# Later placement of the SSD decay preparation (transposes, exponentials, decay spread) among the first SSD projection tiles on PE, ACT and DVE

A Trainium2 kernel in raw Bass, reviewed for correctness before it was run.

## The reference

~~~python
import jax, jax.numpy as jnp
from jax import lax
import numpy as np
import math
D_MODEL = 2048
BATCH = 1
SEQ = 512
DEPTH = 1
MIX_W = D_MODEL
ATT_W = MIX_W // 2
HEAD_DIM = 128
N_ATT_HEADS = ATT_W // HEAD_DIM
CONV_W = MIX_W // 4
CONV_TAPS = 3
POOL_W = MIX_W - ATT_W - CONV_W
POOL_WINDOWS = (2, 4, 8, 16)
POOL_GROUP = POOL_W // len(POOL_WINDOWS)
Q_BLOCK = 128
LN_EPS = 1e-5
DEEPNORM_ALPHA = (2 * DEPTH) ** 0.25
DEEPNORM_BETA = (8 * DEPTH) ** -0.25
IN_WIDTHS = (ATT_W, ATT_W, ATT_W, ATT_W, N_ATT_HEADS,
             CONV_W, CONV_W, CONV_W, CONV_W, POOL_W, POOL_W)
IN_W = sum(IN_WIDTHS)
IN_SPLITS = tuple(sum(IN_WIDTHS[:i + 1]) for i in range(len(IN_WIDTHS) - 1))
def layer_norm(x, g, b):
    x32 = x.astype(jnp.float32)
    mu = jnp.mean(x32, axis=-1, keepdims=True)
    var = jnp.mean(jnp.square(x32 - mu), axis=-1, keepdims=True)
    return ((x32 - mu) * lax.rsqrt(var + LN_EPS) * g + b).astype(x.dtype)
def forgetting_attention(q, k, v, fg_logit, b_f):
    b, s, h, dh = q.shape
    nb = s // Q_BLOCK
    log_f = jax.nn.log_sigmoid(fg_logit.astype(jnp.float32) + b_f.astype(jnp.float32))
    cum = jnp.cumsum(log_f, axis=1)
    cum_k = jnp.transpose(cum, (0, 2, 1))
    q_blocks = q.reshape(b, nb, Q_BLOCK, h, dh).transpose(1, 0, 2, 3, 4)
    c_blocks = cum.reshape(b, nb, Q_BLOCK, h).transpose(1, 0, 3, 2)
    k_pos = jnp.arange(s)
    scale = HEAD_DIM ** -0.5
    def block(args):
        qb, cb, i = args
        logits = jnp.einsum('bqhd,bkhd->bhqk', qb, k).astype(jnp.float32) * scale
        logits = logits + cb[..., None] - cum_k[:, :, None, :]
        q_pos = i * Q_BLOCK + jnp.arange(Q_BLOCK)
        causal = k_pos[None, :] <= q_pos[:, None]
        logits = jnp.where(causal, logits, -jnp.inf)
        p = jax.nn.softmax(logits, axis=-1).astype(v.dtype)
        return jnp.einsum('bhqk,bkhd->bqhd', p, v)
    out = lax.map(block, (q_blocks, c_blocks, jnp.arange(nb)))
    return out.transpose(1, 0, 2, 3, 4).reshape(b, s, h * dh)
def short_conv_mixer(gate_b, gate_c, h, conv_w):
    s = h.shape[1]
    u = gate_c * h
    up = jnp.pad(u, ((0, 0), (CONV_TAPS - 1, 0), (0, 0)))
    y = conv_w[0] * up[:, 0:s]
    for j in range(1, CONV_TAPS):
        y = y + conv_w[j] * up[:, j:j + s]
    return gate_b * y
def multiscale_pool_mixer(u, pool_w, pool_scale):
    s = u.shape[1]
    u32 = u.astype(jnp.float32)
    cs = jnp.pad(jnp.cumsum(u32, axis=1), ((0, 0), (1, 0), (0, 0)))
    t1 = jnp.arange(1, s + 1, dtype=jnp.float32)
    outs = []
    for g, w in enumerate(POOL_WINDOWS):
        sl = slice(g * POOL_GROUP, (g + 1) * POOL_GROUP)
        csg = cs[:, :, sl]
        lagged = jnp.pad(csg[:, :s - w + 1], ((0, 0), (w - 1, 0), (0, 0)))
        count = jnp.minimum(t1, float(w))
        mean = (csg[:, 1:] - lagged) / count[None, :, None]
        z = (mean - u32[:, :, sl]).astype(u.dtype)
        outs.append(jnp.einsum('bsc,cd->bsd', z, pool_w[g]))
    return jnp.concatenate(outs, axis=-1) * pool_scale
def first_inputs(seed: int = 0) -> dict:
    key = jax.random.key(seed)
    ks = jax.random.split(key, 10)
    x = jax.random.normal(ks[0], (BATCH, SEQ, D_MODEL), jnp.float32)
    w_in = jax.random.normal(ks[1], (DEPTH, D_MODEL, IN_W), jnp.float32) * D_MODEL ** -0.5
    b_f = jax.random.uniform(ks[2], (DEPTH, N_ATT_HEADS), jnp.float32, 1.0, 4.0)
    conv_w = jax.random.normal(ks[3], (DEPTH, CONV_TAPS, CONV_W), jnp.float32) * CONV_TAPS ** -0.5
    pool_w = jax.random.normal(ks[4], (DEPTH, len(POOL_WINDOWS), POOL_GROUP, POOL_GROUP),
                               jnp.float32) * POOL_GROUP ** -0.5
    pool_scale = 1.0 + 0.1 * jax.random.normal(ks[5], (DEPTH, POOL_W), jnp.float32)
    w_out = jax.random.normal(ks[6], (DEPTH, MIX_W, D_MODEL), jnp.float32) * (
        MIX_W ** -0.5 * DEEPNORM_BETA)
    ln_g = 1.0 + 0.1 * jax.random.normal(ks[7], (DEPTH, D_MODEL), jnp.float32)
    ln_b = 0.02 * jax.random.normal(ks[8], (DEPTH, D_MODEL), jnp.float32)
    return {"x": x, "w_in": w_in, "b_f": b_f, "conv_w": conv_w, "pool_w": pool_w,
            "pool_scale": pool_scale, "w_out": w_out, "ln_g": ln_g, "ln_b": ln_b}
def first_block(x, w_in, b_f, conv_w, pool_w, pool_scale, w_out, ln_g, ln_b):
    b, s, _ = x.shape
    for l in range(DEPTH):
        proj = jnp.einsum('bsd,de->bse', x, w_in[l])
        (q, k, v, g_att, fg, c_b, c_c, c_h, g_conv, p_u, g_pool) = jnp.split(
            proj, IN_SPLITS, axis=-1)
        heads = (b, s, N_ATT_HEADS, HEAD_DIM)
        y_att = forgetting_attention(q.reshape(heads), k.reshape(heads), v.reshape(heads),
                                     fg, b_f[l]) * jax.nn.silu(g_att)
        y_conv = short_conv_mixer(c_b, c_c, c_h, conv_w[l]) * jax.nn.silu(g_conv)
        y_pool = multiscale_pool_mixer(p_u, pool_w[l], pool_scale[l]) * jax.nn.silu(g_pool)
        y = jnp.concatenate([y_att, y_conv, y_pool], axis=-1)
        y = jnp.einsum('bse,ed->bsd', y, w_out[l])
        x = layer_norm(DEEPNORM_ALPHA * x + y, ln_g[l], ln_b[l])
    return x
CHUNK = 64
D_MIX = D_MODEL
ATTN_WIDTH = D_MIX // 2
SSD_WIDTH = D_MIX - ATTN_WIDTH
ATTN_HEAD_DIM = 128
ATTN_Q_HEADS = ATTN_WIDTH // ATTN_HEAD_DIM
ATTN_KV_HEADS = 2
ROPE_THETA = 500000.0
ROPE_PARTIAL_DIV = 4
IDX_HEADS = 16
IDX_HEAD_DIM = 64
IDX_TOPK_MAX = 256
SSD_HEAD_DIM = 64
SSD_HEADS = SSD_WIDTH // SSD_HEAD_DIM
SSD_GROUPS = 4
SSD_HEADS_PER_GROUP = SSD_HEADS // SSD_GROUPS
SSD_STATE = 128
SSD_CONV = 4
SSD_CHUNK = CHUNK
SSD_XBC_WIDTH = SSD_WIDTH + 2 * SSD_GROUPS * SSD_STATE
DEEPNORM_ALPHA_2 = (2.0 * DEPTH) ** 0.25
DEEPNORM_BETA_2 = (8.0 * DEPTH) ** -0.25
RMS_EPS = 1e-5
IN_WIDTHS_2 = (
    ATTN_Q_HEADS * ATTN_HEAD_DIM,
    ATTN_KV_HEADS * ATTN_HEAD_DIM,
    ATTN_KV_HEADS * ATTN_HEAD_DIM,
    ATTN_WIDTH,
    IDX_HEADS * IDX_HEAD_DIM,
    IDX_HEAD_DIM,
    IDX_HEADS,
    SSD_WIDTH,
    SSD_XBC_WIDTH,
    SSD_HEADS,
)
IN_TOTAL = sum(IN_WIDTHS_2)
VALUE_COL = 2
def _split_cols(u, widths):
    out, start = [], 0
    for w in widths:
        out.append(u[..., start:start + w])
        start += w
    return out
def _layer_norm(x, g, b):
    x32 = x.astype(jnp.float32)
    mu = jnp.mean(x32, axis=-1, keepdims=True)
    var = jnp.mean(jnp.square(x32 - mu), axis=-1, keepdims=True)
    y = (x32 - mu) * lax.rsqrt(var + LN_EPS) * g.astype(jnp.float32) + b.astype(jnp.float32)
    return y.astype(x.dtype)
def _rope_partial(t, pos):
    d = t.shape[-1]
    rot = d // ROPE_PARTIAL_DIV
    half = rot // 2
    inv = ROPE_THETA ** (-jnp.arange(half, dtype=jnp.float32) * 2.0 / rot)
    ang = pos[:, None] * inv[None, :]
    cos = jnp.cos(ang)[:, None, :]
    sin = jnp.sin(ang)[:, None, :]
    t32 = t.astype(jnp.float32)
    x1 = t32[..., :half]
    x2 = t32[..., half:rot]
    out = jnp.concatenate([x1 * cos - x2 * sin, x2 * cos + x1 * sin, t32[..., rot:]], axis=-1)
    return out.astype(t.dtype)
def _dsa_attention(q, k, v, q_idx, k_idx, w_idx):
    bsz, seq = q.shape[0], q.shape[1]
    topk = min(IDX_TOPK_MAX, seq // 4)
    rep = ATTN_Q_HEADS // ATTN_KV_HEADS
    scale = ATTN_HEAD_DIM ** -0.5
    key_chunk = jnp.arange(seq) // CHUNK
    k_idx32 = k_idx.astype(jnp.float32)
    gather = jax.vmap(lambda a, ix: a[ix])
    def block(i):
        start = i * Q_BLOCK
        sl = lambda a: lax.dynamic_slice_in_dim(a, start, Q_BLOCK, axis=1)
        qb, qib, wb = sl(q), sl(q_idx), sl(w_idx)
        q_chunk = (start + jnp.arange(Q_BLOCK)) // CHUNK
        logits = jax.nn.relu(jnp.einsum('bqhd,bsd->bqhs', qib.astype(jnp.float32), k_idx32))
        score = jnp.einsum('bqhs,bqh->bqs', logits, wb.astype(jnp.float32))
        admissible = key_chunk[None, :] <= q_chunk[:, None]
        score = jnp.where(admissible[None], score, -jnp.inf)
        _, sel = lax.top_k(score, topk)
        valid = key_chunk[sel] <= q_chunk[None, :, None]
        kg = gather(k, sel)
        vg = gather(v, sel)
        qg = qb.reshape(bsz, Q_BLOCK, ATTN_KV_HEADS, rep, ATTN_HEAD_DIM)
        s = jnp.einsum('bqgrd,bqkgd->bqgrk', qg, kg).astype(jnp.float32) * scale
        s = jnp.where(valid[:, :, None, None, :], s, -jnp.inf)
        p = jax.nn.softmax(s, axis=-1).astype(vg.dtype)
        o = jnp.einsum('bqgrk,bqkgd->bqgrd', p, vg)
        return o.reshape(bsz, Q_BLOCK, ATTN_Q_HEADS * ATTN_HEAD_DIM)
    out = lax.map(block, jnp.arange(seq // Q_BLOCK))
    return out.transpose(1, 0, 2, 3).reshape(bsz, seq, ATTN_Q_HEADS * ATTN_HEAD_DIM)
def _causal_depthwise_conv(u, w, b):
    c = u.shape[-1]
    y = lax.conv_general_dilated(u, w[:, None, :], window_strides=(1,), padding=[(SSD_CONV - 1, 0)],
                                 dimension_numbers=('NWC', 'WIO', 'NWC'), feature_group_count=c)
    return y + b
def _ssd_mixer(xbc, z, dt_raw, conv_w, conv_b, dt_bias, a_log, d_skip, norm_w):
    bsz, seq, _ = xbc.shape
    G, R, P, N, l = SSD_GROUPS, SSD_HEADS_PER_GROUP, SSD_HEAD_DIM, SSD_STATE, SSD_CHUNK
    nc = seq // l
    xbc = jax.nn.silu(_causal_depthwise_conv(xbc, conv_w, conv_b))
    xs, bm, cm = _split_cols(xbc, (SSD_WIDTH, G * N, G * N))
    xs = xs.astype(jnp.float32).reshape(bsz, nc, l, G, R, P)
    bm = bm.astype(jnp.float32).reshape(bsz, nc, l, G, N)
    cm = cm.astype(jnp.float32).reshape(bsz, nc, l, G, N)
    dt = jax.nn.softplus(dt_raw.astype(jnp.float32) + dt_bias.astype(jnp.float32))
    dt = dt.reshape(bsz, nc, l, G, R)
    a = -jnp.exp(a_log.astype(jnp.float32)).reshape(G, R)
    xdt = xs * dt[..., None]
    a_cum = jnp.cumsum(dt * a, axis=2)
    seg = a_cum[:, :, :, None] - a_cum[:, :, None, :]
    tril = jnp.tril(jnp.ones((l, l), dtype=bool))[:, :, None, None]
    lmat = jnp.exp(jnp.where(tril, seg, -jnp.inf))
    cb = jnp.einsum('bclgn,bcsgn->bclsg', cm, bm)
    y_diag = jnp.einsum('bclsg,bclsgr,bcsgrp->bclgrp', cb, lmat, xdt)
    decay = jnp.exp(a_cum[:, :, -1:] - a_cum)
    states = jnp.einsum('bcsgn,bcsgr,bcsgrp->bcgrpn', bm, decay, xdt)
    chunk_decay = jnp.exp(a_cum[:, :, -1])
    def step(h, inp):
        st, dec = inp
        return h * dec[..., None, None] + st, h
    h0 = jnp.zeros((bsz, G, R, P, N), jnp.float32)
    _, prev = lax.scan(step, h0, (jnp.moveaxis(states, 1, 0), jnp.moveaxis(chunk_decay, 1, 0)))
    prev = jnp.moveaxis(prev, 0, 1)
    y_off = jnp.einsum('bclgn,bcgrpn,bclgr->bclgrp', cm, prev, jnp.exp(a_cum))
    y = y_diag + y_off + d_skip.astype(jnp.float32).reshape(G, R)[:, :, None] * xs
    y = y.reshape(bsz, seq, SSD_WIDTH)
    g = (y * jax.nn.silu(z.astype(jnp.float32))).reshape(bsz, seq, G, SSD_WIDTH // G)
    g = g * lax.rsqrt(jnp.mean(jnp.square(g), axis=-1, keepdims=True) + RMS_EPS)
    return (g.reshape(bsz, seq, SSD_WIDTH) * norm_w.astype(jnp.float32)).astype(z.dtype)
def second_inputs(seed: int = 0) -> dict:
    key = jax.random.key(seed)
    ks = jax.random.split(key, 12)
    x = jax.random.normal(ks[0], (BATCH, SEQ, D_MODEL), jnp.float32)
    blk_keys = jax.random.split(ks[1], len(IN_WIDTHS_2))
    blocks = []
    for j, w in enumerate(IN_WIDTHS_2):
        scale = D_MODEL ** -0.5 * (DEEPNORM_BETA_2 if j == VALUE_COL else 1.0)
        blocks.append(jax.random.normal(blk_keys[j], (DEPTH, D_MODEL, w), jnp.float32) * scale)
    w_in = jnp.concatenate(blocks, axis=-1)
    w_out = jax.random.normal(ks[2], (DEPTH, D_MIX, D_MODEL), jnp.float32) * (D_MIX ** -0.5 * DEEPNORM_BETA_2)
    conv_w = jax.random.normal(ks[3], (DEPTH, SSD_CONV, SSD_XBC_WIDTH), jnp.float32) * SSD_CONV ** -0.5
    conv_b = 0.01 * jax.random.normal(ks[4], (DEPTH, SSD_XBC_WIDTH), jnp.float32)
    u = jax.random.uniform(ks[5], (DEPTH, SSD_HEADS), jnp.float32)
    dt0 = jnp.exp(u * (math.log(0.1) - math.log(0.001)) + math.log(0.001))
    dt_bias = dt0 + jnp.log(-jnp.expm1(-dt0))
    a_log = jnp.log(jax.random.uniform(ks[6], (DEPTH, SSD_HEADS), jnp.float32, 1.0, 16.0))
    d_skip = 1.0 + 0.1 * jax.random.normal(ks[7], (DEPTH, SSD_HEADS), jnp.float32)
    ssd_norm_w = 1.0 + 0.1 * jax.random.normal(ks[8], (DEPTH, SSD_WIDTH), jnp.float32)
    ln_g = 1.0 + 0.1 * jax.random.normal(ks[9], (DEPTH, D_MODEL), jnp.float32)
    ln_b = 0.01 * jax.random.normal(ks[10], (DEPTH, D_MODEL), jnp.float32)
    return {"x": x, "w_in": w_in, "w_out": w_out, "conv_w": conv_w, "conv_b": conv_b,
            "dt_bias": dt_bias, "a_log": a_log, "d_skip": d_skip, "ssd_norm_w": ssd_norm_w,
            "ln_g": ln_g, "ln_b": ln_b}
def second_block(x, w_in, w_out, conv_w, conv_b, dt_bias, a_log, d_skip, ssd_norm_w, ln_g, ln_b):
    bsz, seq, _ = x.shape
    pos = jnp.arange(seq, dtype=jnp.float32)
    h = x
    for layer in range(DEPTH):
        u = jnp.einsum('bsd,de->bse', h, w_in[layer])
        q, k, v, z_attn, q_idx, k_idx, w_idx, z_ssd, xbc, dt_raw = _split_cols(u, IN_WIDTHS_2)
        q = _rope_partial(q.reshape(bsz, seq, ATTN_Q_HEADS, ATTN_HEAD_DIM), pos)
        k = _rope_partial(k.reshape(bsz, seq, ATTN_KV_HEADS, ATTN_HEAD_DIM), pos)
        v = v.reshape(bsz, seq, ATTN_KV_HEADS, ATTN_HEAD_DIM)
        q_idx = _rope_partial(q_idx.reshape(bsz, seq, IDX_HEADS, IDX_HEAD_DIM), pos)
        k_idx = _rope_partial(k_idx[:, :, None, :], pos)[:, :, 0, :]
        w_idx = w_idx * (IDX_HEADS ** -0.5 * IDX_HEAD_DIM ** -0.5)
        o_attn = _dsa_attention(q, k, v, q_idx, k_idx, w_idx) * jax.nn.silu(z_attn)
        o_ssd = _ssd_mixer(xbc, z_ssd, dt_raw, conv_w[layer], conv_b[layer], dt_bias[layer],
                           a_log[layer], d_skip[layer], ssd_norm_w[layer])
        mixed = jnp.concatenate([o_attn, o_ssd.astype(o_attn.dtype)], axis=-1)
        sub = jnp.einsum('bse,ed->bsd', mixed, w_out[layer])
        h = _layer_norm(DEEPNORM_ALPHA_2 * h + sub, ln_g[layer], ln_b[layer])
    return h
def setup_inputs(seed=0):
    out = dict(first_inputs(seed))
    for name, value in second_inputs(seed + 1).items():
        if name != "x":
            out[name + "_2"] = value
    return out
def reference(
    x, w_in, b_f, conv_w, pool_w, pool_scale, w_out, ln_g, ln_b, w_in_2, w_out_2, conv_w_2,
    conv_b_2, dt_bias_2, a_log_2, d_skip_2, ssd_norm_w_2, ln_g_2, ln_b_2,
):
    x = first_block(
        x, w_in, b_f, conv_w, pool_w, pool_scale, w_out, ln_g, ln_b,
    )
    return second_block(
        x, w_in_2, w_out_2, conv_w_2, conv_b_2, dt_bias_2, a_log_2, d_skip_2, ssd_norm_w_2,
        ln_g_2, ln_b_2,
    )
_drawn_inputs = setup_inputs
def setup_inputs(seed=0):
    import zlib
    import numpy as np
    out = dict(_drawn_inputs(seed))
    spreads = {}
    factors = {'pool_scale': 4.027, 'conv_b_2': 8.0, 'd_skip_2': 2.692, 'ln_b_2': 5.569}
    for name, (base, spread) in spreads.items():
        noise = np.random.default_rng([zlib.crc32(name.encode()), seed]).standard_normal(out[name].shape)
        drawn = base * np.exp(spread * noise) if base else spread * noise
        out[name] = __import__('jax').numpy.asarray(drawn.astype(out[name].dtype))
    for name, factor in factors.items():
        out[name] = (out[name] * factor).astype(out[name].dtype)
    return out
~~~

## The kernel before

This version passed the check below.

Parts that the change does not touch are left out, as marked.

~~~python
from contextlib import ExitStack, contextmanager
import concourse.bass as bass
from concourse import mybir
import numpy as np
P = 128
S = 512
D = 2048
QB = S // P
KT = D // P
UNIT = 1024
UK = UNIT // P
HEADS = 8
SSD_HEADS = 16
GROUPS = 4
TOPK = min(256, S // 4)
SCALE = float(P) ** -0.5
W_IDX_SCALE = 16 ** -0.5 * 64 ** -0.5
ALPHA = 2.0 ** 0.25
EPS = 1e-5
BIG = 1e30
INADMISSIBLE = -1e38
TAKEN = -3e38
T_HEAD1 = 1
T_CONV = T_HEAD1 + 4 * HEADS
T_POOL = T_CONV + 4 * 4
T_BACK1 = T_POOL + 2 * 4
T_MISC = T_BACK1 + 16
T_SSD = T_MISC + 1
T_IDX = T_SSD + 6 * GROUPS
T_KV = T_IDX + 8
T_HEAD2 = T_KV + 4
T_BACK2 = T_HEAD2 + 2 * HEADS
T_END = T_BACK2 + 16
ROUNDS = T_END // 2
HALF = D // 2
NORM_CUTS = [(0, 1024, D)] * (QB - 1) + [(0, 1024, 1536, D)]
STORED = [16 * QB, 16 * QB + 16 * (2 * QB + 1)]
LAST_ORDER = [6, 4, 7, 5]
ROW_UNITS = [[4, 5, 6, 7], [2, 3, 4, 6, 7, 5]]
BACK_TILES = 16
X_CUTS = [(0, 2), (2, 4), (4, 8), (8, 12), (12, KT)]
PC = {}
NPAR = 0
# ... lines 44 to 67 left out
BACK_ORDER = [list(range(12)) + [15, 14, 13, 12], list(range(4)) + list(range(8, 16)) + list(range(4, 8))]
EARLY = 4
def block_kernel(nc, x_t, x_rows, w_fg, stream, params, pool_w, ln1, ln2, rope_idx, rope_qk, out):
    fp32, fp32r = mybir.dt.float32, mybir.dt.float32r
    ACT, ALU, AX = mybir.ActivationFunctionType, mybir.AluOpType, mybir.AxisListType.X
    MULT, ADD, SUB, MIN, MAX = ALU.mult, ALU.add, ALU.subtract, ALU.min, ALU.max
    h_rows = nc.dram_tensor("h_rows", [S, D], fp32, kind="Internal").ap()
    decay_dram = nc.dram_tensor("decay_dram", [2 * SSD_HEADS, S], fp32, kind="Internal").ap()
    cum_dram = nc.dram_tensor("cum_dram", [HEADS, S], fp32, kind="Internal").ap()
    with ExitStack() as ctx:
        def sb(name, shape, dt=fp32):
            return ctx.enter_context(nc.sbuf_tensor(name, shape, dt))
        def sem(name):
            return ctx.enter_context(nc.semaphore(name))
# ... lines 82 to 107 left out
        par = sb("par", [P, NPAR])
        cumT = sb("cumT", [SSD_HEADS, S])
        cumN = sb("cumN", [P, QB, 16])
        dtN = sb("dtN", [P, QB, 16])
# ... lines 112 to 121 left out
        top8 = sb("top8", [P, QB, 8])
        ea = sb("ea", [SSD_HEADS, 1])
        table_of = sb("table_of", [P, 1])
        late_hi = [nc.alloc_sbuf_tensor_at("late_hi0", [P, UNIT], fp32r, offset=kT_at),
# ... lines 126 to 148 left out
        XBC = [probs, feats]
        Z = [[probsT[:, 0, :], probsT[:, 1, :]], [feats[:, 4, :], feats[:, 5, :]]]
        LB = [rope_q[:, 0, :], rope_q[:, 1, :], vN[:, 0, :, :].rearrange("p j n -> p (j n)"), gate[:, :]]
        EB = [probsT[:, 3, :], qT[:, :], kT[:, 0, :], kT[:, 1, :]]
        SQ = [tmp[:, :], probsT[:, 2, :]]
        QI = [probs[:, 0, :], probs[:, 1, :], probs[:, 2, :], probs[:, 3, :], probsT[:, 0, :], probsT[:, 1, :],
              feats[:, 0, :], feats[:, 1, :]]
        RELU = [[tmp, qT, vT], [gT, probsT[:, 2, :], probsT[:, 3, :]]]
        banks = [ctx.enter_context(nc.psum_tensor(f"bank{i}", [P, S], fp32)) for i in range(8)]
        ACC, B, O, M = banks[0:2], banks[2:6], banks[6], banks[7]
        SETS = [B, [ACC[1], ACC[0], O, M]]
        BACK_SETS = [SETS, SETS[::-1]]
        TURNED = [B, B, [O, M, B[0], B[1]], [B[2], B[3], O, M]]
        SCORES = [[B[1], B[2], B[3]], [B[0], O, M]]
# ... lines 163 to 189 left out
        ln1_loaded = [sem(f"ln1_loaded{db}") for db in range(4)]
        decay_kept, decay_loaded = sem("decay_kept"), [sem(f"decay_loaded{r}") for r in range(4)]
        prep_turn, prep_turned = sem("prep_turn"), sem("prep_turned")
        prep_ready, decay_spread = sem("prep_ready"), sem("decay_spread")
        idx_roped, idx_scored, idx_summed = sem("idx_roped"), sem("idx_scored"), sem("idx_summed")
# ... lines 195 to 199 left out
        MM_STEPS, VEC_STEPS, EXP_STEPS = 10, 13, 6
        block = ctx.enter_context(nc.Block())
        @block.sync
        def _(sp):
# ... lines 204 to 226 left out
            def load_decay(g, of, bufs):
                for r in range(4):
                    row = SSD_HEADS * of + 4 * g + r
                    sp.dma_start(bufs[r], decay_dram[row:row + 1, :].to_broadcast([P, S])).then_inc(decay_loaded[r], 16)
            m0, p0 = tile_at(T_SSD, 6)
            with sp.Fori(2, m0 + 2) as m:
                for s in range(4):
                    load_next(m, s)
            for g in range(GROUPS):
                for u in range(12):
                    if u == 2 * p0:
                        if g:
                            sp.wait_ge(ssd_mm, MM_STEPS * (g - 1) + 9)
                        else:
                            sp.wait_ge(decay_kept, 32)
                        load_decay(g, 0, LB)
                    load_next(m0 + 2 + 3 * g + u // 4, u % 4)
# ... lines 244 to 282 left out
        def _(pe):
# ... lines 284 to 372 left out
            def turn_cum():
                pe.wait_ge(cum_ready, 1)
                for i in range(QB):
                    last = turn(O[:, 8 * i:8 * i + 8], cumT[0:HEADS, P * i:P * i + P])
                last.then_inc(cum_turned, 1)
            project_first()
# ... lines 379 to 471 left out
            SK = BACK_TILES
# ... lines 473 to 478 left out
            project_half(tile_at(T_SSD, 0), 1)
            def prepare():
                pe.wait_ge(prep_turn, 5)
                srcs = [cumT[:, :]] + [bias[0:SSD_HEADS, k, :] for k in range(4)]
                for k, src in enumerate(srcs):
                    for i in range(QB):
# ... lines 485 to 490 left out
            def idx_scores(t):
                pe.wait_ge(idx_roped, t + 1)
                for i in range(1, QB):
                    n = P * (i + 1)
                    if t:
                        pe.wait_ge(relu_done, 6 * (t - 1) + 2 * i)
                    for half in range(2):
                        lanes = slice(64 * half, 64 * half + 64)
                        if t == 0 and SCORES[half][i - 1] is M:
                            pe.wait_ge(ssd_exp, EXP_STEPS * (GROUPS - 1) + 5)
                        mm(SCORES[half][i - 1][:, 0:n], QI[t][lanes, P * i:n], k_idx[lanes, 0:n]).then_inc(idx_scored, 1)
            def ssd_tile(n):
                project(tile_at(T_SSD, n), T_SSD + n - SK - 1)
            def ssd_turn(g):
                xbc = XBC[g % 2]
                pe.wait_ge(silu_done, 4 * g + 4)
                for c in range(QB):
                    chunk = slice(P * c, P * c + P)
                    last = mm(B[0][:, chunk], xbc[:, 0, chunk], xbc[:, 1, chunk])
                last.then_inc(ssd_mm, 1)
                for src, dst in ((0, B[3]), (2, O), (3, M)):
                    if src == 3 and g:
                        pe.wait_ge(ssd_exp, EXP_STEPS * (g - 1) + 5)
                    for c in range(QB):
                        chunk = slice(P * c, P * c + P)
                        last = turn(dst[:, chunk], xbc[:, src, chunk])
                    last.then_inc(ssd_mm, 1)
            def ssd_states(g):
                pe.wait_ge(ssd_vec, VEC_STEPS * g + 3)
                for c in range(QB - 1):
                    dst = (B[3] if c < 2 else O)[:, 256 * (c % 2):256 * (c % 2) + 256]
                    last = mm(dst, vT[:, P * c:P * c + P], states[:, c, :])
                last.then_inc(ssd_mm, 1)
            def ssd_head(g, r):
                pe.wait_ge(ssd_vec, VEC_STEPS * g + 9 + r)
                lanes = slice(64 * (r % 2), 64 * (r % 2) + 64)
                dst, L, E = B[1 + r // 2], LB[r], EB[r]
                for c in range(QB):
                    chunk = slice(P * c, P * c + P)
                    last = mm(dst[lanes, chunk], xdt[:, c, 64 * r:64 * r + 64], L[:, chunk], True, c == 0)
                    if c:
                        last = mm(dst[lanes, chunk], states[:, c, 64 * r:64 * r + 64], E[:, chunk], False, True)
                last.then_inc(ssd_mm, 1)
            def ssd_squares(g):
                pe.wait_ge(ssd_vec, VEC_STEPS * g + 13)
                mm(M[:, :], ones[:, :], SQ[0], True, False)
                mm(M[:, :], ones[:, :], SQ[1], False, True).then_inc(ssd_mm, 1)
            for it in range(GROUPS + 1):
                g = it - 1
                if it:
                    ssd_tile(6 * it)
                if g >= 1:
                    ssd_squares(g - 1)
                if g >= 0:
                    ssd_turn(g)
                ssd_tile(6 * it + 1)
                if g < 0:
                    prepare()
                else:
                    ssd_states(g)
                ssd_tile(6 * it + 2)
                if g < 0:
                    spread_decay()
                ssd_tile(6 * it + 3)
                if g >= 0:
                    ssd_head(g, 0)
                ssd_tile(6 * it + 4)
                if g >= 0:
                    ssd_head(g, 1)
                ssd_tile(6 * it + 5)
                if g >= 0:
                    ssd_head(g, 2)
                    ssd_head(g, 3)
            project(tile_at(T_IDX, 6), T_IDX + 6 - SK - 1)
            ssd_squares(GROUPS - 1)
            project(tile_at(T_IDX, 7), T_IDX + 7 - SK - 1)
            for t in range(8):
                idx_scores(t)
            project(tile_at(T_KV, 0), T_KV - SK - 1)
            for t in range(1, 4):
                project(tile_at(T_KV, t), T_KV + t - SK - 1)
            project(tile_at(T_HEAD2, 0), T_HEAD2 - SK - 1)
            pe.wait_ge(relu_done, 48)
            pe.wait_ge(acc_taken, T_KV + 4 - SK)
            turn_v(O, feats[:, 2, :])
            turn_v(M, feats[:, 3, :])
            project(tile_at(T_HEAD2, 1), T_HEAD2 - SK)
            pe.wait_ge(k_roped, 1)
            pe.wait_ge(v_ready, HEADS + 2)
            def attn_start2(g, h_ready):
                pe.wait_ge(q_roped, h_ready)
                head_scores(g)
            for g, lo_h, hi_h in ((0, 1, 5), (1, 5, 8)):
                with pe.Fori(lo_h, hi_h) as h:
                    a = HEADS + h - 1
                    attn_start2(g, h)
                    project(tile_at(T_HEAD2, 0, h, 2), T_HEAD2 + 2 * h - SK - 1)
                    head_turn(a)
                    project(tile_at(T_HEAD2, 1, h, 2), T_HEAD2 + 2 * h - SK)
                    head_pv(a, g)
            a = 2 * HEADS - 1
            attn_start2(1, 8)
            pe.wait_ge(acc_taken, T_BACK2 - SK)
            pe.wait_ge(feat_done, a + 16)
            project_back(1, T_BACK2, {1: lambda: head_turn(a), 3: lambda: head_pv(a, 1, B[0])}, {})
        @block.scalar
        def _(act):
            step = Steps(act, act_steps)
            def signal(ins, s, value):
                ins.then_inc(s, 1)
                act.wait_ge(s, value)
            def round_first(u, value):
                act.wait_ge(raw_loaded[2 + u], 16)
                signal(nc.scalar.activation(w_hi[:, 2 + u, :], raw[:, 2 + u, :], ACT.Copy), first_hi, value)
            def round_unit(m, s):
                act.wait_ge(unit_used, 4 * m + s - 3)
                act.wait_ge(raw_loaded[s], 16 * m if s < 2 else 16 * (m + 1))
                value = 4 * m - 3 + (LAST_ORDER.index(s + 4) if isinstance(m, int) and m == ROUNDS - 1 else s)
                signal(nc.scalar.activation(w_hi[:, s, :], raw[:, s, :], ACT.Copy), hi_ready, value)
            def round_late(v, n):
# ... lines 611 to 626 left out
            def head_exps(a):
                for i in range(QB):
                    n = P * (i + 1)
                    act.wait_ge(logits_ready, 4 * a + i + 1)
                    signal(nc.scalar.activation(probs[:, i, 0:n], probs[:, i, 0:n], ACT.Exp, bias=nmax[:, i:i + 1],
                                                scale=-1.0, accum_out=rowsum[:, i:i + 1]),
                           probs_ready, 4 * a + i + 1)
# ... lines 634 to 661 left out
            act.wait_ge(fg_turn, 1)
            step(nc.scalar.activation(ls, ls, ACT.Exp))
            signal(nc.scalar.activation(ls, ls, ACT.Ln, bias=1.0), fg_turn, 2)
            for j, dst in enumerate((qT[:, :], kT[:, 0, :], vT[:, :])):
# ... lines 666 to 668 left out
                if j == 1:
                    act.wait_ge(cum_ready, 1)
                    act.dma_start(cum_dram, cumT[0:HEADS, :]).then_inc(cum_stored, 16)
                if j == 2:
                    act.wait_ge(cum_stored, 16)
# ... lines 674 to 679 left out
            take_gate(t, T_HEAD1 + 4)
            load_table(ACT.Exp)
            for h in range(1, HEADS):
                head_exps(h - 1)
# ... lines 684 to 692 left out
                take_gate(t, T_HEAD1 + 4 * h + 4)
                load_table(ACT.Exp)
            head_exps(HEADS - 1)
            load_table(ACT.Silu)
# ... lines 697 to 775 left out
                        act.wait_ge(rest_normed, 2 * r + i + 1)
                        act.dma_start(out[P * r:P * r + P, NORM_CUTS[r][i]:NORM_CUTS[r][i + 1]], norm_part(r, i))\
                            .then_inc(rows_stored, 16)
                def cut_turned(r):
                    for b in range(4):
                        n, bank = 4 * r + b + 1, TURNED[r][b]
                        if b < 2:
                            act.wait_ge(rows_turned, n)
                            for k in range(4):
                                cols, e = bank[:, P * k:P * k + P], 4 * b + k
                                ins = nc.scalar.activation(cols, cols, ACT.Identity,
                                                           bias=par[:, PC["ln1_b"] + e:PC["ln1_b"] + e + 1],
                                                           scale=par[:, PC["ln1_g"] + e:PC["ln1_g"] + e + 1])
                            signal(ins, act_scaled, 2 * r + b + 1)
                        else:
                            act.wait_ge(bank_scaled, 2 * r + b - 1)
                        signal(nc.scalar.activation(
                            planes_hi[:, 4 * b:4 * b + 4, P * r:P * r + P],
                            bank[:, :].rearrange("p (k n) -> p k n", k=4), ACT.Copy), plane_hi, 32 + n)
                def store_z(r):
                    act.wait_ge(rest_scaled, r + 1)
                    act.dma_start(h_rows[P * r:P * r + P, :], row(r)).then_inc(rows_stored, 16)
                if blk == 0:
                    root(0)
                    scale_rows(0, half_row(0, 0))
                    root(1)
                    scale_rows(1, half_row(1, 0))
                    cut_turned(0)
                    root(2)
                    scale_rows(2, half_row(2, 0))
                    turn_round(tile_at(first, 14))
                    cut_turned(1)
                    turn_round(tile_at(first, 15))
                    root(3)
                    scale_rows(3, half_row(3, 0))
                    cut_turned(2)
                    cut_turned(3)
                    for r in range(QB):
                        store_z(r)
                else:
                    for r in range(QB):
                        root(r)
                        if r:
                            store_rows(r - 1)
                    store_rows(QB - 1)
            back_and_norm(0, T_BACK1, x_rows, {EARLY: lambda: turn_round(tile_at(T_POOL, 7))})
            SK = BACK_TILES
            act.wait_ge(planes_ready, 48)
            turn_round(tile_at(T_MISC, 0))
            take(tile_at(T_MISC, 0), gT[:, :], T_MISC - SK + 1)
            R = [bias[0:SSD_HEADS, k, :] for k in range(4)]
            act.wait_ge(prep_turn, 1)
            step(nc.scalar.activation(ea[:, :], par[0:SSD_HEADS, PC["a_log"]:PC["a_log"] + 1], ACT.Exp))
            step(nc.scalar.activation(R[1], R[1], ACT.Exp))
            signal(nc.scalar.activation(R[1], R[1], ACT.Ln, bias=1.0), prep_turn, 2)
            act.wait_ge(prep_turn, 3)
            step(nc.scalar.activation(R[1], R[1], ACT.Exp))
            signal(nc.scalar.activation(R[2], cumT[:, :], ACT.Exp), prep_turn, 4)
            act.dma_start(decay_dram[0:SSD_HEADS, :], cumT[:, :]).then_inc(decay_kept, 16)
            act.dma_start(decay_dram[SSD_HEADS:2 * SSD_HEADS, :], R[2]).then_inc(decay_kept, 16)
            def ssd_silu(it, k):
                act.wait_ge(acc_taken, T_SSD - SK + 6 * it + k + 1)
                xbc = XBC[it % 2][:, k, :]
                signal(nc.scalar.activation(xbc, xbc, ACT.Silu), silu_done, 4 * it + k + 1)
            def ssd_tile(it, k):
                n = 6 * it + k
                m, p = tile_at(T_SSD, n)
                round_unit(m + 1, 2 * p)
                if it < GROUPS and 1 <= k <= 4:
                    ssd_silu(it, k - 1)
                round_unit(m + 1, 2 * p + 1)
                if k == 0 and it >= 2:
                    ssd_root(it - 2)
                if it == GROUPS:
                    if k == 0:
                        act.wait_ge(feat_done, 16 + 2 * (it - 1))
                    take((m, p), QI[k], T_SSD - SK + n + 1)
                elif k >= 4:
                    if it >= 2:
                        act.wait_ge(feat_done, 16 + 2 * (it - 1))
                    if it == 1:
                        act.wait_ge(rows_stored, STORED[0])
                    act.wait_ge(acc_taken, T_SSD - SK + n)
                    take((m, p), Z[it % 2][k - 4], T_SSD - SK + n + 1, ACT.Silu)
            def ssd_exps(g, r):
                act.wait_ge(ssd_vec, VEC_STEPS * g + 5 + r)
                signal(nc.scalar.activation(LB[r], LB[r], ACT.Exp), ssd_exp, EXP_STEPS * g + r + 1)
            def ssd_root(g):
                act.wait_ge(ssd_mm, MM_STEPS * g + 10)
                n = EXP_STEPS * g + 5
                signal(nc.scalar.activation(gT[:, :], M[:, :], ACT.Ln, bias=EPS, scale=1.0 / 256), ssd_exp, n)
                signal(nc.scalar.activation(gT[:, :], gT[:, :], ACT.Exp, scale=-0.5), ssd_exp, n + 1)
            def relu_scores(t):
                for i in range(1, QB):
                    for half in range(2):
                        n = 6 * t + 2 * i - 1 + half
                        act.wait_ge(idx_scored, n)
                        if t:
                            act.wait_ge(idx_summed, n - 6)
                        w = P * (i + 1)
                        signal(nc.scalar.activation(RELU[half][i - 1][:, 0:w], SCORES[half][i - 1][:, 0:w], ACT.Relu),
                               relu_done, n)
            for it in range(GROUPS + 1):
                for k in range(6):
                    ssd_tile(it, k)
                    if it == 1 and k == 0:
                        act.wait_ge(rows_stored, STORED[0])
                        act.dma_start(rope_i, rope_idx).then_inc(rope_i_loaded, 16)
                    if it and k == 2:
                        for r in range(4):
                            ssd_exps(it - 1, r)
            t = tile_at(T_IDX, 6)
            turn_round(t)
            act.dma_start(rope_q[:, :, :], rope_qk).then_inc(rope_q_loaded, 16)
            ssd_root(GROUPS - 1)
            act.wait_ge(feat_done, 16 + 2 * GROUPS)
            take(t, QI[6], T_IDX - SK + 7)
            t = tile_at(T_IDX, 7)
            turn_round(t)
            take(t, QI[7], T_IDX - SK + 8)
            for t in range(8):
                relu_scores(t)
            for k, dst in enumerate((kT[:, 0, :], kT[:, 1, :], feats[:, 2, :], feats[:, 3, :])):
                t = tile_at(T_KV, k)
                turn_round(t)
                take(t, dst, T_KV - SK + k + 1)
            t = tile_at(T_HEAD2, 0)
# ... lines 903 to 911 left out
            take_gate(t, T_HEAD2 - SK + 2)
            load_table(ACT.Exp)
            def head_tiles2(h):
                head_exps(HEADS + h - 1)
# ... lines 916 to 928 left out
                take_gate(t, T_HEAD2 - SK + 2 * h + 2)
                load_table(ACT.Exp)
            with step.loop(1, HEADS - 1, 2) as h:
                head_tiles2(h)
# ... lines 933 to 935 left out
        def _(dve):
            V = nc.vector
# ... lines 938 to 1012 left out
            step(stt(xs, xs, 0.0, ls, MIN, SUB))
            signal(V.tensor_tensor_scan(cumT[0:HEADS, :], probs[0:HEADS, 0, :], xs, 0.0, MULT, ADD), cum_ready, 1)
            dve.wait_ge(cum_turned, 1)
            step(V.tensor_copy(cumN[:, :, 0:HEADS], O[:, 0:32].rearrange("p (i h) -> p i h", i=QB)))
# ... lines 1017 to 1128 left out
                    row_done(2)
                    cut_turned(0)
                    scales(2)
                    scale_rest(2)
                    scale_turned(1)
                    row_done(3)
                    cut_turned(1)
                    scales(3)
                    scale_rest(3)
                    scale_turned(2)
                    cut_turned(2)
                    scale_turned(3)
                    cut_turned(3)
                else:
                    dve.wait_ge(ln_loaded, 32)
                    for r in range(QB):
                        row_done(r)
                        scales(r)
                        norm_rows(r)
            back_and_norm(0, T_BACK1)
            SK = BACK_TILES
            def rope(dst, src, lanes, table, mask, ins_signal, value, scratch):
                waited()
                step(V.stream_shuffle(scratch[0:lanes, :], src[0:lanes, :], mask))
                step(V.tensor_mul(scratch[0:lanes, :], scratch[0:lanes, :], table[0:lanes, 1, :]))
                step(V.tensor_mul(dst[0:lanes, :], src[0:lanes, :], table[0:lanes, 0, :]))
                ins = V.tensor_add(dst[0:lanes, :], dst[0:lanes, :], scratch[0:lanes, :])
                if ins_signal is None:
                    step(ins)
                else:
                    signal(ins, ins_signal, value)
            swap8 = [i + 8 if i < 8 else i - 8 if i < 16 else i for i in range(32)]
            swap16 = [(i + 16) % 32 for i in range(32)]
            R = [bias[0:SSD_HEADS, k, :] for k in range(4)]
            dve.wait_ge(acc_taken, T_MISC - SK + 1)
            step(V.tensor_copy(R[0], gT[64:80, :]))
            step(V.tensor_scalar(R[0], R[0], par[0:SSD_HEADS, PC["dt_bias"]:PC["dt_bias"] + 1], None, ADD))
            signal(stt(R[1], R[0], -1.0, R[0], MULT, MIN), prep_turn, 1)
            step(V.tensor_copy(R[3], gT[96:112, :]))
            step(V.tensor_scalar(R[3], R[3], W_IDX_SCALE, None, MULT))
            step(V.tensor_copy(k_idx[0:64, :], gT[0:64, :]))
            step(V.memset(R[2], 1.0))
            dve.wait_ge(prep_turn, 2)
            step(stt(R[0], R[0], 0.0, R[1], MAX, ADD))
            step(V.tensor_scalar(R[1], R[0], ea[:, 0:1], -1.0, MULT, MULT))
            for c in range(QB):
                chunk = slice(P * c, P * c + P)
                step(V.tensor_tensor_scan(cumT[:, chunk], R[2][:, chunk], R[1][:, chunk], 0.0, MULT, ADD))
            for c in range(QB):
                chunk, end = slice(P * c, P * c + P), P * c + P - 1
                ins = V.tensor_scalar(R[1][:, chunk], cumT[:, chunk], -1.0, cumT[:, end:end + 1], MULT, ADD)
                if c < QB - 1:
                    step(ins)
                else:
                    signal(ins, prep_turn, 3)
            dve.wait_ge(prep_turn, 4)
            signal(V.tensor_mul(R[1], R[1], R[0]), prep_turn, 5)
            def take_prepared():
                dve.wait_ge(prep_turned, 1)
                for k, dst in enumerate((cumN, dtN, wN, ecumN, widxN)):
                    ins = V.tensor_copy(dst[:, :, :], M[:, 64 * k:64 * k + 64].rearrange("p (c h) -> p c h", c=QB))
                    if k < 4:
                        step(ins)
                    else:
                        signal(ins, prep_ready, 1)
            def take_decay():
                dve.wait_ge(decay_spread, 1)
                step(V.tensor_copy(chunk_decay[:, :, :], O[:, 0:64].rearrange("p (c h) -> p c h", c=QB)))
            def conv_tile(n):
                it, k = divmod(n, 6)
                if it == GROUPS:
                    dve.wait_ge(acc_taken, T_SSD - SK + n + 1)
                    rope(QI[k], QI[k], P, rope_i, swap8, idx_roped, k + 1, padded[:, 16:16 + S])
                    return
                dve.wait_ge(unit_used, 2 * (T_SSD + n) + 2)
                dve.wait_ge(acc_taken, T_SSD - SK + n)
                src, dst, ch = ACC[(T_SSD + n) % 2], XBC[it % 2][:, k, :], 4 * it + k
                step(V.tensor_scalar(dst, src[:, :], col("conv_w2", 4 * ch + 3), col("conv_b2", ch), MULT, ADD))
                for back in (1, 2, 3):
                    ins = stt(dst[:, back:S], src[:, 0:S - back], col("conv_w2", 4 * ch + 3 - back), dst[:, back:S], MULT, ADD)
                    if back < 3:
                        step(ins)
                    else:
                        signal(ins, acc_taken, T_SSD - SK + n + 1)
            def ssd_rows(g):
                mm0, vv0 = MM_STEPS * g, VEC_STEPS * g
                dve.wait_ge(ssd_mm, mm0 + 2)
                signal(V.tensor_copy(vT[:, :], B[3][:, :]), ssd_vec, vv0 + 1)
                for t, src in ((0, O), (1, M)):
                    dve.wait_ge(ssd_mm, mm0 + 3 + t)
                    for col_of, dst in ((dtN, xdt), (wN, states)):
                        for h in range(2):
                            d = dst[:, :, P * t + 64 * h:P * t + 64 * h + 64]
                            x = src[:, :].rearrange("p (c f) -> p c f", c=QB)[:, :, 64 * h:64 * h + 64]
                            ins = V.tensor_mul(d, x, col_of[:, :, at(4 * g + 2 * t + h)].to_broadcast([P, QB, 64]))
                            if col_of is wN and h:
                                signal(ins, ssd_vec, vv0 + 2 + t)
                            else:
                                step(ins)
            def segments(g, r, value):
                dve.wait_ge(decay_loaded[r], 32 * (g + 1))
                for c in range(QB):
                    cols = LB[r][:, P * c:P * c + P]
                    ins = V.tensor_scalar(cols, cols, cumN[:, c, at(4 * g + r)], 0.0, SUB, MIN)
                    if c < QB - 1:
                        step(ins)
                    else:
                        signal(ins, ssd_vec, VEC_STEPS * g + value)
            def operands(g, r, value):
                dve.wait_ge(ssd_exp, EXP_STEPS * g + r + 1)
                L, E = LB[r], EB[r]
                step(V.tensor_mul(L, L, B[0][:, :]))
                signal(V.tensor_mul(E, E, XBC[g % 2][:, 1, :]), ssd_vec, VEC_STEPS * g + value)
            def ssd_carry(g):
                dve.wait_ge(ssd_mm, MM_STEPS * g + 5)
                step(V.tensor_copy(states[:, 1, :], B[3][:, 0:256]))
                for c in (1, 2):
                    new, old = states[:, c + 1, :], states[:, c, :]
                    dec = chunk_decay[:, c, at(4 * g, 4)].unsqueeze(2).to_broadcast([P, 4, 64])
                    step(V.tensor_mul(new.rearrange("p (h f) -> p h f", h=4), old.rearrange("p (h f) -> p h f", h=4), dec))
                    ins = V.tensor_add(new, new, (B[3][:, 256:512] if c == 1 else O[:, 0:256]))
                    if c == 1:
                        step(ins)
                    else:
                        signal(ins, ssd_vec, VEC_STEPS * g + 4)
            def ssd_gated(g):
                dve.wait_ge(ssd_mm, MM_STEPS * g + 9)
                dve.wait_ge(acc_taken, T_SSD - SK + 6 * g + 6)
                for t in range(2):
                    sq, z = SQ[t], Z[g % 2][t]
                    step(stt(sq, XBC[g % 2][:, 2 + t, :], col("d_skip", 2 * g + t), B[1 + t][:, :], MULT, ADD))
                    step(V.tensor_mul(z, z, sq))
                    ins = V.tensor_mul(sq, z, z)
                    if t:
                        signal(ins, ssd_vec, VEC_STEPS * g + 13)
                    else:
                        step(ins)
            def ssd_normed(g):
                dve.wait_ge(ssd_exp, EXP_STEPS * g + 6)
                for t in range(2):
                    signal(stt(feats[:, HEADS + 2 * g + t, :], Z[g % 2][t], col("norm_w", 2 * g + t), gT[:, :],
                               MULT, MULT), feat_done, 17 + 2 * g + t)
            conv_tile(0)
            take_prepared()
            conv_tile(1)
            conv_tile(2)
            take_decay()
            conv_tile(3)
            for it in range(1, GROUPS + 1):
                g = it - 1
                if it >= 2:
                    ssd_gated(it - 2)
                else:
                    dve.wait_ge(rows_stored, STORED[0])
                if it < GROUPS:
                    conv_tile(6 * it)
                if it >= 2:
                    ssd_normed(it - 2)
                ssd_rows(g)
                scores = B[0][:, :].rearrange("p (c n) -> p c n", c=QB)
                step(V.tensor_mul(scores, scores, upper[:, :].unsqueeze(1).to_broadcast([P, QB, P])))
                if it == GROUPS:
                    conv_tile(6 * it)
                conv_tile(6 * it + 1)
                ssd_carry(g)
                for r in range(4):
                    segments(g, r, 5 + r)
                if it == 1:
                    dve.wait_ge(rope_i_loaded, 16)
                    rope(k_idx, k_idx, 64, rope_i, swap8, None, 0, bias[:, 0, :])
                    step(V.tensor_copy(k_idx[64:128, :], k_idx[0:64, :]))
                conv_tile(6 * it + 2)
                operands(g, 0, 9)
                operands(g, 1, 10)
                conv_tile(6 * it + 3)
                operands(g, 2, 11)
                operands(g, 3, 12)
                if it == GROUPS:
                    conv_tile(6 * it + 4)
            ssd_gated(GROUPS - 1)
            conv_tile(6 * GROUPS + 5)
            ssd_normed(GROUPS - 1)
            def sum_scores(t):
                for i in range(1, QB):
                    for half in range(2):
                        n = 6 * t + 2 * i - 1 + half
                        w = P * (i + 1)
                        dve.wait_ge(relu_done, n)
                        relu, wi = RELU[half][i - 1][:, 0:w], widxN[:, i, 2 * t + half:2 * t + half + 1]
                        if t == 0 and half == 0:
                            ins = V.tensor_scalar(bias[:, i, 0:w], relu, wi, None, MULT)
                        else:
                            ins = stt(bias[:, i, 0:w], relu, wi, bias[:, i, 0:w], MULT, ADD)
                        signal(ins, idx_summed, n)
            def rope_q_idx(t):
                dve.wait_ge(acc_taken, T_IDX - SK + t + 1)
                rope(QI[t], QI[t], P, rope_i, swap8, idx_roped, t + 1, padded[:, 16:16 + S])
            rope_q_idx(6)
            rope_q_idx(7)
            for t in range(8):
                sum_scores(t)
            for i in range(1, QB):
                step(V.memset(bias[0:64, i, P * i + 64:P * i + P], INADMISSIBLE))
# ... lines 1332 to 1401 left out
def kernel(**inputs):
# ... lines 1403 to 1457 left out
    args = [nc.dram_tensor(f"in_{n}", v.shape, _mybir.dt.from_np(v.dtype), kind="ExternalInput").ap()
            for n, v in arrays.items()]
    out = nc.dram_tensor("out", (S, D), _mybir.dt.float32, kind="ExternalOutput").ap()
# ... lines 1461 to 1464 left out
~~~

## The change

The preparation of the SSD step sizes and decays is a chain that crosses DVE, ACT and PE, and the first SSD projection tiles had to wait behind it. The change moves each link later by about one tile. ACT rounds the next weight units before its decay exponentials, and DVE convolves tile 0 before the scaling product. PE projects tile 2 before the transposes into `M` and tile 3 before the spread into `O`. The `prep_turn`, `prep_turned`, `prep_ready` and `decay_spread` handshakes keep their values, so the tensor engine should stall less at the start of the SSD phase.

~~~diff
--- before.py
+++ after.py
@@ -543,17 +543,17 @@
                     ssd_squares(g - 1)
                 if g >= 0:
                     ssd_turn(g)
                 ssd_tile(6 * it + 1)
-                if g < 0:
-                    prepare()
-                else:
+                if g >= 0:
                     ssd_states(g)
                 ssd_tile(6 * it + 2)
                 if g < 0:
+                    prepare()
+                ssd_tile(6 * it + 3)
+                if g < 0:
                     spread_decay()
-                ssd_tile(6 * it + 3)
-                if g >= 0:
+                else:
                     ssd_head(g, 0)
                 ssd_tile(6 * it + 4)
                 if g >= 0:
                     ssd_head(g, 1)
@@ -827,13 +827,14 @@
             act.wait_ge(prep_turn, 1)
             step(nc.scalar.activation(ea[:, :], par[0:SSD_HEADS, PC["a_log"]:PC["a_log"] + 1], ACT.Exp))
             step(nc.scalar.activation(R[1], R[1], ACT.Exp))
             signal(nc.scalar.activation(R[1], R[1], ACT.Ln, bias=1.0), prep_turn, 2)
-            act.wait_ge(prep_turn, 3)
-            step(nc.scalar.activation(R[1], R[1], ACT.Exp))
-            signal(nc.scalar.activation(R[2], cumT[:, :], ACT.Exp), prep_turn, 4)
-            act.dma_start(decay_dram[0:SSD_HEADS, :], cumT[:, :]).then_inc(decay_kept, 16)
-            act.dma_start(decay_dram[SSD_HEADS:2 * SSD_HEADS, :], R[2]).then_inc(decay_kept, 16)
+            def prepare_exps():
+                act.wait_ge(prep_turn, 3)
+                step(nc.scalar.activation(R[1], R[1], ACT.Exp))
+                signal(nc.scalar.activation(R[2], cumT[:, :], ACT.Exp), prep_turn, 4)
+                act.dma_start(decay_dram[0:SSD_HEADS, :], cumT[:, :]).then_inc(decay_kept, 16)
+                act.dma_start(decay_dram[SSD_HEADS:2 * SSD_HEADS, :], R[2]).then_inc(decay_kept, 16)
             def ssd_silu(it, k):
                 act.wait_ge(acc_taken, T_SSD - SK + 6 * it + k + 1)
                 xbc = XBC[it % 2][:, k, :]
                 signal(nc.scalar.activation(xbc, xbc, ACT.Silu), silu_done, 4 * it + k + 1)
@@ -843,8 +844,10 @@
                 round_unit(m + 1, 2 * p)
                 if it < GROUPS and 1 <= k <= 4:
                     ssd_silu(it, k - 1)
                 round_unit(m + 1, 2 * p + 1)
+                if n == 0:
+                    prepare_exps()
                 if k == 0 and it >= 2:
                     ssd_root(it - 2)
                 if it == GROUPS:
                     if k == 0:
@@ -1180,10 +1183,11 @@
                 if c < QB - 1:
                     step(ins)
                 else:
                     signal(ins, prep_turn, 3)
-            dve.wait_ge(prep_turn, 4)
-            signal(V.tensor_mul(R[1], R[1], R[0]), prep_turn, 5)
+            def prepare_scaled():
+                dve.wait_ge(prep_turn, 4)
+                signal(V.tensor_mul(R[1], R[1], R[0]), prep_turn, 5)
             def take_prepared():
                 dve.wait_ge(prep_turned, 1)
                 for k, dst in enumerate((cumN, dtN, wN, ecumN, widxN)):
                     ins = V.tensor_copy(dst[:, :, :], M[:, 64 * k:64 * k + 64].rearrange("p (c h) -> p c h", c=QB))
@@ -1268,13 +1272,14 @@
                 for t in range(2):
                     signal(stt(feats[:, HEADS + 2 * g + t, :], Z[g % 2][t], col("norm_w", 2 * g + t), gT[:, :],
                                MULT, MULT), feat_done, 17 + 2 * g + t)
             conv_tile(0)
+            prepare_scaled()
+            conv_tile(1)
             take_prepared()
-            conv_tile(1)
             conv_tile(2)
+            conv_tile(3)
             take_decay()
-            conv_tile(3)
             for it in range(1, GROUPS + 1):
                 g = it - 1
                 if it >= 2:
                     ssd_gated(it - 2)
~~~

## The check

The check is the build for the chip, then a run in the instruction-level simulator with its race detector on. The run must end, and the outputs must be finite and agree with the reference within bounds. The ways it can end:

A. it passes
B. a data race: two accesses to the same memory (SBUF, PSUM or DRAM) that nothing orders, a PSUM bank conflict among them
C. a semaphore race: a wait that different increments can meet, or an increment or clear that is not ordered with a wait and can change what the wait sees
D. deadlock or hang: instructions wait on each other for ever, whether the build finds the cycle, the simulator stops, or the run times out
E. NaN or inf turns up in an output or on the way
F. wrong values: finite, but they differ from the reference by more than the check allows
G. a read of memory that was never written or still holds another tile's data, or an access out of bounds
H. the build refuses the kernel: no space, an operand or instruction that the hardware rules do not allow, or a check of the builder such as low-precision accumulation
I. the chip stops the program with an error

## The review, before the run

**The `prep_turn` chain.** The increments stay 1 (DVE), 2 (ACT), 3 (DVE), 4 (ACT in `prepare_exps`), 5 (DVE in `prepare_scaled`). `if n == 0: prepare_exps()` runs once. Each value still has one producer, and each engine still waits for its predecessor.

**Deadlock.** T_SSD is 74, so tile 0 is round 37, p = 0.
- ACT rounds (38,0) and (38,1) before `prepare_exps`. They need `unit_used` 149 and 150, which PE's tile 74 supplies.
- PE `ssd_tile(2)` needs those units and `conv_tile(0)`, and both come before any wait on `prep_turn` 4.
- `prepare` needs `prep_turn` 5, which follows `conv_tile(0)` and ACT.
- `take_prepared` needs PE past tile 2. `spread_decay` needs `prep_ready`, which needs only `conv_tile(1)` and `take_prepared`. `take_decay` needs PE past tile 3. There is no cycle.
- SP waits on `decay_kept` only after `Fori(2, m0 + 2)`, with m0 = 40, has loaded rounds through 41. Round 38 does not hang on it.

**SBUF.** `conv_tile(0)` writes `probs[:, 0, :]` and does not touch `bias` or `cumT`. The rows of `bias` are next overwritten by the `rope` of `k_idx` at it = 1, after `take_prepared` has waited for `prep_turned`. This is safe.

**Bank M.** `prepare` writes it and `take_prepared` reads it. The next writer is `ssd_turn(0)`, which waits `silu_done` 4. `take_prepared` still stands before `conv_tile(2)` and `conv_tile(3)` on DVE, so `acc_taken` to ACT's silu to `silu_done` covers the read. This is safe.

**Bank O.** This place deserves the least trust. `spread_decay` writes it, `take_decay` reads `O[:, 0:64]` on DVE, and `ssd_turn(0)` overwrites all of O with `turn(dst[:, chunk], xbc[:, src, chunk])` for `(2, O)`. The only wait in `ssd_turn` that applies at g = 0 is `pe.wait_ge(silu_done, 4 * g + 4)`. The wait on `ssd_exp` is guarded by `if src == 3 and g`.

Before the change, `take_decay` came ahead of `conv_tile(3)`. Its read was therefore ordered by `conv_tile(3)`'s `acc_taken`, then `ssd_silu(0, 3)`, then `silu_done` 4, then PE. Now `conv_tile(3)` signals first and `take_decay` follows, so that chain no longer contains the read.

Other edges could close it, so the waits PE makes between `spread_decay` and the write matter. With T_SSD − SK = 58, tile n is taken at value 59 + n.
- `ssd_tile(4)` waits 61, which is `conv_tile(2)`.
- `ssd_tile(5)` waits 62, which is `conv_tile(3)`, still before `take_decay`.
- `ssd_tile(6)` waits 63, which is ACT's take of tile 4. ACT itself waited only for 62.
- The weight waits go through GpSimd to ACT and SP, whose shown waits there do not depend on `take_decay`.
- The first DVE signal after `take_decay` is `conv_tile(6)` at 65. PE first needs it for `ssd_tile(8)`, after the turn.
- `ssd_vec` is first incremented in `ssd_rows(0)`, and PE first waits on it in `ssd_states(0)`, also after the turn.

So nothing shown orders DVE's read of O before PE's write of O. By time there is ample slack: three projection tiles run between the spread and the turn, while `take_decay` only follows `conv_tile(3)`. The values would probably come out right. A detector that follows semaphore order should still report the pair. The Trainium skill's PSUM page also says that a TensorE write and a VectorE read of one bank and quadrant must be kept apart by semaphores.

**Numerics, shapes, initialisation.** The arithmetic and operands are unchanged, and `chunk_decay` is still written before `ssd_carry(0)` on the same engine. The body of `spread_decay` is not shown, but the change does not alter it.

Chances: A 11%, B 81%, C 2%, D 2%, E 0.5%, F 2%, G 0.5%, H 0.5%, I 0.5%.

Forecast: B.

## The result

The version failed with a data race.

~~~text
PsumBankConflict: PSUM bank conflict (core 0): PE WRITE(bank6) and the earlier DVE READ(bank6) both use PSUM bank 6, partitions 0-31, and nothing orders them: the earlier instruction is DVE instruction #438 and engine PE is only synchronized with DVE instructions through #437. Two engines may not access one 2048-byte PSUM bank within the same 32-partition quadrant at the same time, reads included and whether or not their bytes overlap (here partitions 0-127 on DVE and 0-127 on PE): the bank is one single-ported RAM per partition and the hardware does not arbitrate. On trn2 the NEFF runs to completion and NRT reports TRAINIUM_NC_ERROR_TYPE_PSUM_COLLISION (NRT_EXEC_COMPLETED_WITH_ERR, code 1004), a colliding read can return corrupted data and a colliding Activation or DVE write is mostly dropped; measured for every pairing of a PE write, an Activation read or write and a DVE read or write in one block, clean across quadrants and across banks. Order the two with a semaphore wait, or put them on different banks. (neuron-cc's scheduler fences such pairs, in a pass concourse does not run; Tile serializes the accesses to each PSUM bank.)
Prior Instruction I-10619 : DVE TensorCopy wait:S[decay_spread]>=1 out=[dt.float32@chunk_decay_set:[[64, 128], [1, 64]]] in=[dt.float32@bank6_set:[[512, 128], [1, 64]]]  update:S[dve_steps]++1
Current Instruction I-4611 :  PE Matmult out=[dt.float32@bank6_set:[[512, 128], [1, 128]]] in=[dt.float32@ident_set:[[128, 128], [1, 128]], dt.float32@probs_set+1024:[[2048, 128], [1, 128]]] start_tensor_calc=True stop_tensor_calc=True is_transpose=True tile_size=(128, 128) tile_position=(0, 0) 
~~~

## The repair

A later version passed the same check. Against the failing version:

~~~diff
--- before.py
+++ after.py
@@ -1271,20 +1271,20 @@
                 dve.wait_ge(ssd_exp, EXP_STEPS * g + 6)
                 for t in range(2):
                     signal(stt(feats[:, HEADS + 2 * g + t, :], Z[g % 2][t], col("norm_w", 2 * g + t), gT[:, :],
                                MULT, MULT), feat_done, 17 + 2 * g + t)
             conv_tile(0)
             prepare_scaled()
             conv_tile(1)
             take_prepared()
             conv_tile(2)
+            take_decay()
             conv_tile(3)
-            take_decay()
             for it in range(1, GROUPS + 1):
                 g = it - 1
                 if it >= 2:
                     ssd_gated(it - 2)
                 else:
                     dve.wait_ge(rows_stored, STORED[0])
                 if it < GROUPS:
                     conv_tile(6 * it)
                 if it >= 2:
~~~

## Why

**The two accesses.** The tool names bank 6, which the kernel calls `O` (`ACC, B, O, M = banks[0:2], banks[2:6], banks[6], banks[7]`). The earlier access is the DVE copy in `take_decay`. Its printed form waits on `S[decay_spread]>=1`, writes `chunk_decay` and reads 64 columns of the bank, as in `O[:, 0:64]`.

The later access is a PE transpose whose input is `probs_set+1024`. A row of `probs` has 2048 elements in blocks of 512, so offset 1024 is the start of block 2. That is `xbc[:, 2, chunk]` with c = 0, where `xbc` is `XBC[0] = probs`. It is the first transpose of the `(2, O)` pass in `ssd_turn`. `spread_decay` runs once, before the first `ssd_turn`, so this is `ssd_turn(0)`.

**The missing edge.** The failing version has this order on DVE:

`conv_tile(3)`
`take_decay()`

With T_SSD − SK = 74 − 16 = 58, `conv_tile(3)` raises `acc_taken` to 62 with its last instruction. The `take_decay` copy comes after that signal and updates only `dve_steps`.

In the printed code, PE learns of `conv_tile(3)` before the turn in two main ways:
- `ssd_tile(5)` waits for `acc_taken` 57 + 5 = 62, which is `conv_tile(3)`.
- `pe.wait_ge(silu_done, 4 * g + 4)` asks for 4. ACT's `ssd_silu(0, 3)` gives that value after waiting for `acc_taken` 62.

`ssd_tile(6)` waits for 63, but that value is ACT's take of tile 4, and ACT had itself waited only for 62. DVE's next signal to PE after the copy is `conv_tile(6)` at 65. PE asks for it in `ssd_tile(8)`, after the turn. `ssd_vec` is first awaited in `ssd_states(0)`, also after the turn.

PE therefore knows of everything through `conv_tile(3)` and misses the next DVE instruction. This fits the message: the read is DVE #438 and PE is "only synchronized with DVE instructions through #437".

In the version before the change, `take_decay()` stood ahead of `conv_tile(3)`. The same `acc_taken` 62 then also vouched for the read of `O`, although no line states that role.

**The repair.** It moves one line, so that DVE runs `conv_tile(2)`, `take_decay()`, `conv_tile(3)`. `acc_taken` 62 now follows the copy, and both PE routes above carry it to `ssd_turn(0)`. This is a real order between the read and the overwrite, so it cures the fault.

It makes no cycle. `take_decay` needs PE past `ssd_tile(3)` and the spread. `ssd_tile(3)` waits for `acc_taken` 60, which is `conv_tile(1)`. `conv_tile(3)` already waited for tile 3's matmuls through `unit_used`, so the added DVE wait is essentially the spread itself.

**What was not at fault.** The rest of the change stays in the passing version: `prepare_exps`, `prepare_scaled`, the later `prepare()` and `spread_decay()` on PE, and `take_prepared()` after `conv_tile(1)`. Bank `M` stayed ordered because its reader still preceded `conv_tile(2)` and `conv_tile(3)`.

**Not settled.** No run shows whether the failing version would have produced wrong values. The step class and `project` are not printed, so matching #437 to `conv_tile(3)`'s last instruction rests on code order and on the count differing by one. No run shows a gain or loss in time. A PE wait on a new semaphore raised by the copy, placed before `ssd_turn(0)` first writes `O`, should also close the gap (not run).

## On a chip

The hazard exists on the chip as well: the Trainium skill's page on PSUM says the hardware neither arbitrates nor stalls when a TensorE write and a VectorE read meet in one bank and quadrant, raises `PSUM_COLLISION` and can return wrong data to the reader. By the code, three projection tiles and ACT's silu of tile 3 lie between the spread and the overwrite, so the two would probably not meet in time; no chip run is shown, and nothing but timing keeps them apart.

## The review in hindsight

The review was right in letter and in place. The deciding step was to ask of bank `O` which DVE signal follows its read: "Now `conv_tile(3)` signals first and `take_decay` follows, so that chain no longer contains the read." It then closed the other ways out with numbers (`acc_taken` 61, 62, 63 and 65, and the first `ssd_vec` wait) instead of trusting the slack in time. It also separated `M` from `O` correctly: the same kind of move was harmless for `M` because two signalling tiles still followed its reader. The passing repair, which moves only `take_decay()`, agrees with that finding and with its clearing of the `prep_turn` chain. No real flaw shows. Its remark that the values would probably come out right remains untested.

## What to carry to other kernels

When a read of a shared PSUM bank is moved on its engine, find the semaphore increment that used to follow it and that the bank's next writer depends on, directly or through another engine. the read moves past that increment, the order through it is lost even though no wait or value was edited, and another chain must be found or added, unless the read is moved back or the two are put on different banks or in different 32-partition quadrants. Check each moved consumer against the next writer of its bank as well as against its own producer. Slack in time does not count as order.
